# A change to a kernel

A Trainium2 kernel in Tile. Each change is traced through the code before it is run; then its result is given, and at the end why.

## The inputs

From the reference program:

~~~python
D_MODEL = 1024
BATCH = 1
SEQ = 1024
DEPTH = 1
CHUNK = 64
Q_BLOCK = 128
POOL_WINDOWS = (2, 4, 8, 16)
N_POOL_GROUPS = len(POOL_WINDOWS)
POOL_GROUP_DIM = D_MODEL // 8
POOL_DIM = N_POOL_GROUPS * POOL_GROUP_DIM
N_HEADS = 8
HEAD_DIM = D_MODEL // 16
V_HEAD_DIM = 2 * HEAD_DIM
QK_DIM = N_HEADS * 2 * HEAD_DIM
V_DIM = N_HEADS * V_HEAD_DIM
IN_DIM = POOL_DIM + 2 * QK_DIM + V_DIM
D_FF = 4 * D_MODEL
N_BRANCHES = 2
EPS = 1e-6
kernel_name = "hybrid_pool_diffattn_gated_encoder"
_drawn_inputs = setup_inputs
def setup_inputs(seed: int = 0) -> dict:
    key = jax.random.key(seed)
    ks = jax.random.split(key, 20)
    f32 = jnp.float32
    def nrm(k, shape, fan_in):
        return jax.random.normal(k, shape, f32) * (fan_in ** -0.5)
    def gain(k, shape):
        return 1.0 + 0.05 * jax.random.normal(k, shape, f32)
    return {
        "x": jax.random.normal(ks[0], (BATCH, SEQ, D_MODEL), f32),
        "g_mix": gain(ks[1], (DEPTH, D_MODEL)),
        "w_in": nrm(ks[2], (DEPTH, D_MODEL, IN_DIM), D_MODEL),
        "w_pool_grp": nrm(ks[3], (DEPTH, N_POOL_GROUPS, POOL_GROUP_DIM, POOL_GROUP_DIM), POOL_GROUP_DIM),
        "pool_scale": gain(ks[4], (DEPTH, POOL_DIM)),
        "g_q": gain(ks[5], (DEPTH, HEAD_DIM)),
        "g_k": gain(ks[6], (DEPTH, HEAD_DIM)),
        "lambda_qk": 0.1 * jax.random.normal(ks[7], (DEPTH, 4, HEAD_DIM), f32),
        "g_sub": gain(ks[8], (DEPTH, V_HEAD_DIM)),
        "w_branch_pool": nrm(ks[9], (DEPTH, POOL_DIM, D_MODEL), POOL_DIM),
        "w_branch_attn": nrm(ks[10], (DEPTH, V_DIM, D_MODEL), V_DIM),
        "w_gate": nrm(ks[11], (DEPTH, D_MODEL, N_BRANCHES * D_MODEL), D_MODEL),
        "b_gate": 0.01 * jax.random.normal(ks[12], (DEPTH, N_BRANCHES * D_MODEL), f32),
        "w_out": nrm(ks[13], (DEPTH, D_MODEL, D_MODEL), D_MODEL),
        "g_ffn": gain(ks[14], (DEPTH, D_MODEL)),
        "w_up": nrm(ks[15], (DEPTH, D_MODEL, D_FF), D_MODEL),
        "w_down": nrm(ks[16], (DEPTH, D_FF, D_MODEL), D_FF),
    }
def setup_inputs(seed=0):
    import zlib
    import numpy as np
    out = dict(_drawn_inputs(seed))
    spreads = {}
    factors = {'pool_scale': 2.671, 'g_q': 2.828, 'g_k': 2.782, 'g_sub': 2.739, 'b_gate': 8.0}
    for name, (base, spread) in spreads.items():
        noise = np.random.default_rng([zlib.crc32(name.encode()), seed]).standard_normal(out[name].shape)
        drawn = base * np.exp(spread * noise) if base else spread * noise
        out[name] = __import__('jax').numpy.asarray(drawn.astype(out[name].dtype))
    for name, factor in factors.items():
        out[name] = (out[name] * factor).astype(out[name].dtype)
    return out
~~~

## The kernel

This version passes the check below. Parts that the changes do not touch are left out, as marked.

~~~python
from contextlib import ExitStack, contextmanager, nullcontext
import concourse.bass as bass
import concourse.tile as tile
from concourse import mybir
from concourse.masks import make_identity
from concourse._compat import with_exitstack
F32 = mybir.dt.float32
F32R = mybir.dt.float32r
I32 = mybir.dt.int32
AF = mybir.ActivationFunctionType
ALU = mybir.AluOpType
AX = mybir.AxisListType
PSUM = bass.MemoryType.PSUM
DRAM = bass.MemoryType.DRAM
P = 128
S = 1024
D = 1024
NT = S // P
NK = D // P
# ... lines 20 to 23 left out
EPS = 1e-6
MASKED = 1.0e30
BIG = 3.0e38
LAMBDA_INIT = 0.2
N_U, N_W, N_RAW, N_V = 11, 8, 2, 6
N_FW, N_FR, N_FO = 4, 2, 2
N_Q, N_QN = 2, 3
N_Z, N_S, N_T, N_F = 2, 2, 2, 1
N_YU = 5
N_QKVW = 8 * H
NX = [-9, -9, -9, -9, 2, 2, 3, 3]
LX = [-2, -2, -2, -2, 0, 0, 1, 1]
FU = 170
N_W1, N_W2 = 9, 16
POOL_W = (3,)
# ... lines 39 to 51 stand in the diff
}
O_TAIL = "a0 70 n0 71 n1 72 n2 40 s0 n3 73 41 s1 42 t0 s2 43 t1 s3"
A_ROOM = {"1": 1, "2": 0, "6": 1, "5": 0, "3": 1, "7": 0, "4": 1}
N_OP, N_E1, N_E2, N_R1, N_R2 = 8, 11, 6, 4, 3
@with_exitstack
def encoder_kernel(
    ctx: ExitStack,
    tc: tile.TileContext,
    x: bass.AP,
    g_mix: bass.AP,
    w_in: bass.AP,
# ... lines 63 to 77 left out
):
    nc = tc.nc
    x, out = x[0], out[0]
    w_in, w_gate, w_out = w_in[0], w_gate[0], w_out[0]
# ... lines 82 to 84 left out
    dram = ctx.enter_context(tc.tile_pool(name="dram", bufs=1, space=DRAM))
    ops = ctx.enter_context(ExitStack())
    wpool = ops.enter_context(tc.tile_pool(name="wpool", bufs=1))
# ... lines 88 to 90 left out
    fwpool = mix.enter_context(tc.tile_pool(name="fwpool", bufs=N_FW))
# ... lines 92 to 94 left out
    fq = attn.enter_context(tc.tile_pool(name="fq", bufs=1))
    up = attn.enter_context(tc.tile_pool(name="up", bufs=N_U))
    ps_z = mix.enter_context(tc.tile_pool(name="ps_z", bufs=N_Z, space=PSUM))
    ps_f = mix.enter_context(tc.tile_pool(name="ps_f", bufs=N_F, space=PSUM))
    def pad(pool_, n):
        pool_.tile([P, n], F32, tag=f"pad{n}", name=f"pad{n}")
    pad(fq, 32)
    hcount = [0]
    def htile(shape, dt, name, th):
        if th == 0:
            hcount[0] += 1
        return (hp1 if th else hp0[(hcount[0] - 1) // 4 % 2]).tile(shape, dt, tag="H", name=name)
    def ut(shape, dt, name):
        return up.tile(shape, dt, tag="U", name=name)
    def raw(shape, name):
        return rpool.tile(shape, F32, tag="raw", name=name)
    def f(ap):
        return ap.bitcast(F32)
    def split(hi, lo, src, lo_eng=None):
        made = nc.scalar.copy(hi, src)
        (lo_eng or nc.vector).tensor_tensor(lo, src, f(hi), op=ALU.subtract)
        return made
    def mm3(ps, lhs_hi, lhs_lo, rhs_hi, rhs_lo, first, last, more=False):
        kw = {"skip_group_check": True} if more else {}
        nc.tensor.matmul(ps, lhs_hi, rhs_hi, start=first, stop=False, **kw)
        nc.tensor.matmul(ps, lhs_hi, rhs_lo, start=False, stop=False, **kw)
        return nc.tensor.matmul(ps, lhs_lo, rhs_hi, start=False, stop=last, **kw)
    wcount = [0]
    def wt(shape, name, dt=F32R):
        wcount[0] += 1
        if wcount[0] > N_QKVW and (wcount[0] - N_QKVW - 1) % (N_W + N_FW) >= N_W:
            return fw_tile(shape, name, dt)
        return w_tile(shape, name, (wcount[0] - 1 - (N_QKVW if wcount[0] > N_QKVW else 0)) % (N_W if wcount[0] <= N_QKVW else N_W + N_FW) // 4 % 2, dt)
    def w_tile(shape, name, i, dt=F32R):
        return wpool.tile(shape, dt, tag=f"W{int(i)}", name=name, bufs=N_W // 2)
    fwcount, fw_all = [0], [True]
    def fw_tile(shape, name, dt=F32R):
        n = fwcount[0]
        fwcount[0] += 1
        return fwpool.tile(shape, dt, tag="fT" if fw_all[0] and n // 2 % 2 else "fw", name=name, bufs=N_FW // 2)
    def fo_tile(name):
        return fp.tile([P, 528], F32, tag="fo", name=name, bufs=N_FO)
    def fr_tile(shape, name):
        return fp.tile(shape, F32, tag="fr", name=name, bufs=N_FR)
    def fu_tile(name):
        return fq.tile([P, S], F32, tag="fu", name=name)
    def load_cols(src, c0, name, nk=NK):
        rw = raw([P, nk, P], f"r{name}")
        nc.sync.dma_start(rw, src[0 : nk * P, c0 : c0 + P].rearrange("(kk p) c -> p kk c", p=P))
        ws = []
        for j in range(0, nk, 4):
            w = wt([P, 2, 4, P], f"w{name}_{j}")
            split(w[:, 0], w[:, 1], rw[:, j : j + 4, :], nc.gpsimd)
            ws.append(w)
        return ws
    def load_cols2(src, c0, name):
        rw = raw([P, 4, 2 * P], f"r{name}")
        nc.sync.dma_start(rw, src[0 : 4 * P, c0 : c0 + 2 * P].rearrange("(kk p) c -> p kk c", p=P))
        ws = []
        for j in range(2):
            w = wt([P, 2, 4, P], f"w{name}_{j}")
            split(w[:, 0], w[:, 1], rw[:, :, j * P : (j + 1) * P], nc.gpsimd)
            ws.append([w])
        return ws
    loads = {}
    def load_rows(src, r0, c0, name, tile_fn):
        rw = raw([P, 2, 512], f"r{name}")
        loads[name[:2]] = nc.sync.dma_start(rw, src[r0 : r0 + 2 * P, c0 : c0 + 512].rearrange("(kk p) c -> p kk c", p=P))
        ws = []
        for j in range(2):
            w = tile_fn([P, 2, 512], f"w{name}_{j}")
            split(w[:, 0], w[:, 1], rw[:, j, :], nc.gpsimd)
            ws.append(w)
        return ws
    def proj_T(ps, ws, rhs, th, nk=NK):
        for k in range(nk):
            w = ws[k // 4]
            r_hi, r_lo = rhs(k, th)
            mm3(ps, w[:, 0, k % 4, :], w[:, 1, k % 4, :], r_hi, r_lo, k == 0, k == nk - 1)
        return ps
    def load_split(src, r0, name, tile_fn, scale=None):
        rw = raw([P, S], f"r{name}") if scale is None else wt([P, S], f"r{name}", F32)
        nc.sync.dma_start(rw, src[r0 : r0 + P, :])
        if scale is not None:
            rbs, row = scale
            n = S // len(rbs)
            for i, rb in enumerate(rbs):
                js = slice(i * n, (i + 1) * n)
                nc.sync.dma_start(rb, row[js].partition_broadcast(P))
                nc.vector.scalar_tensor_tensor(rw[:, js], rw[:, js], gs, rb, op0=ALU.mult, op1=ALU.mult)
        ts = []
        for th in range(2):
            t = tile_fn([P, 2, 512], F32R, f"{name}_{th}", th)
            split(t[:, 0, :], t[:, 1, :], rw[:, th * 512 : (th + 1) * 512])
            ts.append(t)
        return ts
    def gate(gts, c):
        for gt, c0, c1 in gts:
            for th in range(c0 // 512, c1 // 512):
                nc.sync.dma_start(gt[:, th * 512 - c0 : th * 512 - c0 + 512], gd[c % NK][th if c < NK else 3 - th])
            nc.scalar.activation(gt, gt, AF.Sigmoid, bias=cols[:, c : c + 1], scale=1.0 if c < NK else -1.0)
    def whole(g):
        return [(g, 0, S)], [g[:, 0:512], g[:, 512:S]]
    def pair(t):
        return t[:, 0, :], t[:, 1, :]
    def branch_pool(d, ws, ps_fn):
        m = htile([P, S], F32, f"mp{d}", 1)
        for th in range(2):
            ps = proj_T(ps_fn(f"bp{d}_{th}"), ws, lambda k, th: pair(ypT[k][th]), th, nk=4)
            nc.scalar.copy(m[:, th * 512 : (th + 1) * 512], ps)
        mp.append(m)
# ... lines 206 to 218 left out
    g_cols = const.tile([P, NK], F32, name="g_cols")
    y_dram = dram.tile([D, S], F32, name="y_dram")
    r_dram = dram.tile([H, S], F32, name="r_dram")
    p_dram = dram.tile([POOLD, S], F32, name="p_dram")
    gd = [dram.tile([4, P, 512], F32, name=f"gd{c}") for c in range(NK)]
    gw_sum = {i: dram.tile([S // 2, D], F32, name=f"gw_sum{i}") for i in "1234"}
    h_dram = [[dram.tile([S // 2, 512], F32, name=f"h_dram{i}{j}") for j in range(2)] for i in range(2)]
    t2_dram = dram.tile([S // 2, 512], F32, name="t2_dram")
    yd = dram.tile([S, D], F32, name="yd")
    marks = {}
    def rsq(dst, ss, n, c):
        nc.vector.tensor_scalar(dst, ss, c, EPS, op0=ALU.mult, op1=ALU.add)
        marks["POOL"] = nc.gpsimd.tensor_tensor(dst, dst, mhalf[:, :n], op=ALU.pow).ins
    def norm_transpose(xt, gb, t, dst, hn, small, banks):
        th, c0 = t // 4, (t % 4) * P
# ... lines 234 to 237 left out
        for j in range(2):
            js = slice(j * 512, (j + 1) * 512)
            nc.vector.scalar_tensor_tensor(hn[:, js], xt[:, js], rs, gb[:, js], op0=ALU.mult, op1=ALU.mult)
            trp, trtag = banks[j % len(banks)]
            ps = trp.tile([P, 512], F32, tag=trtag, name=f"hps{t}_{j}")
            for i in range(4):
                k = 4 * j + i
                nc.tensor.transpose(ps[:, i * P : (i + 1) * P], hn[:, k * P : (k + 1) * P], identf)
            for i in range(2):
                kp = 2 * j + i
                src = ps[:, i * 256 : (i + 1) * 256].rearrange("p (a b) -> p a b", a=2)
                h_hi[t] = split(dst[kp, th, 0][:, :, c0 : c0 + P], dst[kp, th, 1][:, :, c0 : c0 + P], src)
    h_hi = {}
    def alloc_T(tile_fn, prefix, th):
        return {
            (kp, th, hl): tile_fn([P, 2, 512], F32R, f"{prefix}{kp}_{th}_{hl}", th)
# ... lines 254 to 270 stand in the diff
        pool, tag = (ps_f, "f") if nb[0] % 3 == 0 else (ps_z, "z")
        return pool.tile([P, 512], F32, tag=tag, name=name)
    def fill_bank(name):
        return ps_f.tile([P, 512], F32, tag="f", name=name)
    def fill_proj(ws, th, name, bank_fn=fill_bank):
        ps = bank_fn(name)
        for k in range(NK):
            w = ws[k // 4]
            mm3(
                ps, w[:, 0, k % 4, :], w[:, 1, k % 4, :],
# ... lines 281 to 293 stand in the diff
            nc.scalar.copy(u[:, th * 512 : (th + 1) * 512], ps)
            n0 = 16 * th
            src = u[:, 512 * th - n0 : 512 * (th + 1)]
            n = 512 + n0
            cur, sh = src, 1
            while sh < win:
                nxt = fo_tile(f"sum{g}_{th}_{sh}")
                nc.gpsimd.tensor_copy(nxt[:, 0:sh], cur[:, 0:sh])
                nc.vector.tensor_tensor(nxt[:, sh:n], cur[:, sh:n], cur[:, 0 : n - sh], op=ALU.add)
                cur = nxt
                sh *= 2
            e = 0
            if th == 0:
                e = win - 1
                nc.vector.tensor_tensor(cur[:, 0:e], cur[:, 0:e], inv[:, 0:e], op=ALU.mult)
                nc.vector.tensor_tensor(cur[:, 0:e], cur[:, 0:e], src[:, 0:e], op=ALU.subtract)
            e += n0
            nc.vector.scalar_tensor_tensor(
                cur[:, e:n], cur[:, e:n], 1.0 / win, src[:, e:n], op0=ALU.mult, op1=ALU.subtract
# ... lines 313 to 318 stand in the diff
            yp = fo_tile(f"yps{g}_{th}")
            nc.scalar.activation(yp[:, 0:512], ps, AF.Copy, scale=cols[:, 16 + g : 17 + g])
            nc.scalar.dma_start(p_dram[g * P : (g + 1) * P, th * 512 : (th + 1) * 512], yp[:, 0:512])
    def gate_sums(what):
        def wq(i, j):
            return w_gate[j * 512 : (j + 1) * 512, i * D : (i + 1) * D]
        n = int(what[1])
        if what[0] in "hi":
            kp, th = n // 2, n % 2
            dst = h_dram[kp // 2][th][kp % 2 * 256 : kp % 2 * 256 + 256, :].rearrange("(i p) c -> p i c", p=P)
            if what[0] == "i":
                with tc.issue_after(marks["POOL"]):
                    nc.gpsimd.dma_start(dst, f(hT[kp, th, 1]), accum_op=ALU.add)
# ... lines 332 to 373 stand in the diff
            "5": (gw_sum["1"], 0, c0), "6": (gw_sum["2"], 0, c0), "7": (gw_sum["3"], 0, c0),
# ... lines 375 to 430 stand in the diff
        ps_o = ph.enter_context(tc.tile_pool(name="ps_o", bufs=1, space=PSUM))
        ps_t = ph.enter_context(tc.tile_pool(name="ps_t", bufs=N_T, space=PSUM))
        def s1(shape, dt, name, tag, bufs=1):
            return sp.tile(shape, dt, tag=tag, name=name, bufs=bufs)
        xs = {}
        queued = {}
        in_turn = [True]
        @contextmanager
        def behind():
            with ExitStack() as stack:
                for ins in queued.values():
                    stack.enter_context(tc.issue_after(ins))
                yield
        def q(make, *args, **kw):
            if not in_turn[0]:
                return make(*args, **kw)
            with behind():
                done = make(*args, **kw)
            queued[done.ins.engine] = done.ins
            return done
        def utf(shape, name):
            return ut(shape, F32, name)
        def kv_tiles(h):
            K = [ut([P, 2, 512], F32R, f"K{h}_{i}") for i in range(2)]
            V = [ut([P, 4, 2, P], F32R, f"V{h}_{i}") for i in range(2)]
            KV[h] = (K, V)
        def load_x(t):
            xs[t] = htile([P, D], F32, f"x{t}", 1) if t < 2 else ut([P, D], F32, f"x{t}")
# ... lines 459 to 461 left out
        w_qkv = w_in[:, POOLD:].rearrange("(kk p) (s c) -> p kk s c", p=P, s=3)
        Wh = {}
        raws = {}
        def load_w(h, kp, raw_fn=raw):
            rw = raw_fn([P, 2, 384], f"rqkv{h}_{kp}")
            for i in range(2):
                q(
                    nc.sync.dma_start, rw[:, i, :].rearrange("p (s c) -> p s c", s=3),
                    w_qkv[:, 2 * kp + i, :, h * P : (h + 1) * P],
                )
            raws[h, kp] = rw
        def hn_tile(t):
            if t == 0:
                return htile([P, D], F32, "hn0", 1)
            return fu_tile(f"hn{t}") if FU >> t & 1 else ut([P, D], F32, f"hn{t}")
        def norm_x(t):
            if t % 4 == 0:
                hT.update(alloc_T(htile, "hT", t // 4))
            norm_transpose(xs.pop(t), gmb, t, hT, hn_tile(t), sp, [(ps_t, "tr"), (ps_s, "sc")])
        def split_w(h, kp, eng):
            rw = raws.pop((h, kp))
            for i in range(2):
                w = wt([P, 2, 384], f"wqkv{h}_{2 * kp + i}")
                split(w[:, 0, :], w[:, 1, :], rw[:, i, :], eng)
                Wh.setdefault(h, []).append(w)
        KV = {}
        hT = {}
# ... lines 489 to 496 left out
        def early(shape, name):
            return htile(shape, F32, name, 1)
        g_rows = early([NK, P], "g_rows")
# ... lines 500 to 513 left out
        hT.update(alloc_T(htile, "hT", 0))
        gmb = ut([P, D], F32, "gmb")
# ... lines 516 to 524 left out
        def scale(t):
            xt, hn, ss, s1_, rs = row[t]
            if t < 2:
                q(
                    dve.tensor_tensor_reduce, out=hn[:, 512:D], in0=xt[:, 512:D], in1=xt[:, 512:D],
                    scale=1.0, scalar=D * EPS, op0=ALU.mult, op1=ALU.add, accum_out=s1_,
# ... lines 531 to 533 left out
                q(dve.tensor_scalar, rs, s1_, ss, 1.0 / D, op0=ALU.add, op1=ALU.mult)
            else:
                q(dve.tensor_scalar, rs, ss, 1.0 / D, EPS, op0=ALU.mult, op1=ALU.add)
            if t == 0:
                q(dve.tensor_tensor, hn[:, 0:512], xt[:, 0:512], gmb[:, 0:512], op=ALU.mult)
            q(pol.tensor_tensor, rs, rs, mhalf[:, 0:1], op=ALU.pow)
        def scale_1():
            xt, hn, ss, s1_, rs = row[1]
            q(dve.tensor_scalar, rs, s1_, ss, 1.0 / D, op0=ALU.add, op1=ALU.mult)
            q(pol.tensor_tensor, rs, rs, mhalf[:, 0:1], op=ALU.pow)
        def turn(t, j):
            xt, hn, ss, s1_, rs = row[t]
            js = halves[j]
# ... lines 547 to 557 left out
        def split_h(t, kp, ps):
            src = ps[:, kp % 2 * 256 : (kp % 2 + 1) * 256].rearrange("p (a b) -> p a b", a=2)
            hi, lo = (hT[kp, 0, hl][:, :, t * P : (t + 1) * P] for hl in range(2))
            h_hi[t] = q(act.copy, hi, src)
            q(dve.tensor_tensor, lo, src, f(hi), op=ALU.subtract)
        def split_k(k, hi=True):
# ... lines 564 to 585 left out
        h0 = [turn(0, j) for j in range(2)]
# ... lines 587 to 599 left out
        h1 = [turn(1, 0)]
# ... lines 601 to 612 left out
        h2 = [turn(2, j) for j in range(2)]
# ... lines 614 to 618 left out
        rows = sp.tile([32, P], F32, name="rows")
# ... lines 620 to 641 left out
        def small_params():
            nc.vector.tensor_tensor(lp, lqk[:, 0:4:2, :], lqk[:, 1:4:2, :], op=ALU.mult)
            nc.vector.tensor_reduce(ls, lp, axis=AX.X, op=ALU.add)
            nc.scalar.activation(ls, ls, AF.Exp)
            nc.vector.scalar_tensor_tensor(
                nlam, ls[:, 1:2], -LAMBDA_INIT, ls[:, 0:1], op0=ALU.add, op1=ALU.subtract
# ... lines 648 to 650 left out
        nlam = sp.tile([P, 1], F32, name="nlam")
# ... lines 652 to 658 left out
        def head_start(h):
            kv_tiles(h)
            Zs[h] = sp.tile([P, 2, NT], F32, tag="Z", name=f"Z{h}", bufs=2)
# ... lines 662 to 665 left out
        def stage_qkv(h, t):
            th, c0 = t // 4, (t % 4) * P
            z = ps_z.tile([P, 512], F32, tag="z", name=f"z{h}_{t}")
            st[h, t] = {"z": z}
            for k in range(NK):
                l_hi = hT[k // 2, th, 0][:, k % 2, c0 : c0 + P]
                l_lo = hT[k // 2, th, 1][:, k % 2, c0 : c0 + P]
                w = Wh[h][k]
                mm3(z[:, 0:384], l_hi, l_lo, w[:, 0, :], w[:, 1, :], k == 0, k == NK - 1)
                yield
        def stage_prep(h, t):
# ... lines 677 to 680 left out
            nc.scalar.activation(
                sq[:, :, 0:HD], z[:, 0:256].rearrange("p (a b) -> p a b", a=4), AF.Square, scale=HD ** -0.5
            )
            nc.vector.tensor_reduce(ms, sq, axis=AX.X, op=ALU.add)
            marks["POOL"] = nc.gpsimd.tensor_tensor(ms, ms, mhalf[:, 0:4], op=ALU.pow).ins
            split(V[th][:, t % 4, 0, :], V[th][:, t % 4, 1, :], z[:, 256:384])
            qn = s1([P, 4, HD], F32, f"qn{h}_{t}", "qn", N_QN)
            nc.vector.tensor_tensor(
# ... lines 689 to 691 left out
                op=ALU.mult,
            )
            st[h, t] = {"qn": qn}
            yield
        def stage_qkT(h, t):
            th, c0 = t // 4, (t % 4) * P
            if t == 0:
                nc.gpsimd.tensor_scalar(gghs[h], gcol, -(2.0 ** (h + 1)), None, op0=ALU.mult)
# ... lines 700 to 710 left out
            c1 = c0 + 2 * P
            for m in range(2):
                own, other = halves[m], halves[1 - m]
                q, k = tr[own, 0 : 2 * P], tr[own, 2 * P : 4 * P]
                k_hi, q_hi = K[own, m, c0:c1], Q[own, m, 0, :]
                g = gghs[h][own]
                nc.scalar.activation(k_hi, k, AF.Copy, scale=g)
                nc.vector.scalar_tensor_tensor(K[other, m, c0:c1], k, g, f(k_hi), op0=ALU.mult, op1=ALU.subtract)
                nc.scalar.copy(q_hi, q)
                nc.vector.tensor_tensor(Q[other, m, 0, :], q, f(q_hi), op=ALU.subtract)
                nc.vector.tensor_tensor(Q[own, m, 1, :], q, f(q_hi), op=ALU.subtract)
                nc.scalar.copy(Q[other, m, 1, :], q)
            for j in range(2):
                st[h, t + j]["Q"] = Q[:, :, :, j * P : (j + 1) * P]
            yield
        def stage_scores(h, t):
            K, Q = KV[h][0], st[h, t]["Q"]
            n = (t + 1) * P
            if t < 4:
                sb = ut([P, 2, 512], F32, f"s{h}_{t}")
                s = [sb[:, 0, :], sb[:, 1, :]]
            else:
                s = [ut([P, S], F32, f"s{h}_{t}_{i}") for i in range(2)]
            nm = sp.tile([P, 2, 2], F32, tag="nm", name=f"nm{h}_{t}", bufs=3)
            Z = Zs[h]
            o0 = S - P - P * t
            for i in range(2):
                last = None
                for c in range(0, n, 512):
# ... lines 740 to 742 left out
                    dst = sc[:, 0:w]
                    if w == P:
                        rhs = rhs.unsqueeze(1).broadcast_to([P, 2, P])
                        dst = sc[:, 0 : 2 * P].rearrange("p (a b) -> p a b", a=2)
                    nc.tensor.matmul(dst, Q[:, i, 0, :], rhs, start=True, stop=False)
                    nc.tensor.matmul(dst, Q[:, i, 1, :], rhs, start=False, stop=True)
                    acc = nm[:, i, c // 512 : c // 512 + 1]
                    nc.vector.tensor_tensor_reduce(
                        out=s[i][:, c : c + w], in0=sc[:, 0:w], in1=dist[:, o0 + c : o0 + c + w],
                        scale=2.0 ** -(h + 1), scalar=BIG if last is None else last,
                        op0=ALU.add, op1=ALU.min, accum_out=acc,
                    )
# ... lines 755 to 768 stand in the diff
            if (h, t) == (H - 1, NT - 1):
                nc.vector.tensor_scalar(zero, Z[:, 1, t : t + 1], 0.0, None, op0=ALU.mult)
            st[h, t]["a"] = s[0]
            yield
        def new_AT(h, p):
            views, groups = {}, []
            for j in range(0, 2 * p + 2, 4):
                if 2 * p + 2 - j >= 4:
                    hi = ut([P, 4, 256], F32R, f"AT{h}_{p}_{j}h")
                    lo = ut([P, 4, 256], F32R, f"AT{h}_{p}_{j}l")
                else:
                    b = ut([P, 2, 2, 256], F32R, f"AT{h}_{p}_{j}")
                    hi, lo = b[:, 0], b[:, 1]
                groups.append((hi, lo))
                for i in range(min(4, 2 * p + 2 - j)):
                    views[j + i] = (hi[:, i, :], lo[:, i, :])
            for v in views[2 * p + 1]:
                nc.gpsimd.memset(f(v[:, 0:P]), 0.0)
            ATs[h, p] = (views, groups)
        def stage_aT(h, t):
# ... lines 789 to 791 left out
            groups = ATs[h, p][1]
            a = st[h, t]["a"]
            for j in range((t + 4) // 4):
# ... lines 795 to 801 left out
                hi, lo = groups[j]
                split(hi[:, 0:nb, qc : qc + P], lo[:, 0:nb, qc : qc + P], src)
                if j == (t + 4) // 4 - 1:
                    del st[h, t]
                yield
        def stage_pv(h, p):
            V, views = KV[h][1], ATs.pop((h, p))[0]
            po = ps_o.tile([P, 512], F32, tag="o", name=f"po{h}_{p}")
            nkt = 2 * p + 2
            for kt in range(nkt):
                v = V[kt // 4]
                mm3(
# ... lines 814 to 816 left out
                if kt % 2 and kt < nkt - 1:
                    yield
# ... lines 819 to 821 left out
            nc.scalar.copy(oS, po[:, 0:256])
# ... lines 823 to 826 left out
            split(oqs[:, 0, :], oqs[:, 1, :], oq)
            st[h, p, "o"] = (po, oq, oqs)
            yield
        def stage_ssq(h, p):
            po, oq, oqs = st.pop((h, p, "o"))
            nc.tensor.matmul(po[:, 256:512], ones, oqs[:, 0, :], start=True, stop=False)
            nc.tensor.matmul(po[:, 256:512], ones, oqs[:, 1, :], start=False, stop=True)
            for i in range(2):
                nc.vector.tensor_tensor_reduce(
                    out=oq[:, i * P : (i + 1) * P], in0=po[:, 256 + i * P : 256 + (i + 1) * P], in1=identf,
                    scale=1.0, scalar=0.0, op0=ALU.mult, op1=ALU.add,
                    accum_out=SS[h][:, 2 * p + i : 2 * p + i + 1],
                )
            yield
        def stage_norm(h):
# ... lines 842 to 844 left out
            nc.vector.tensor_tensor(r, SS[h], rz, op=ALU.mult)
            nc.vector.tensor_tensor(r, r, rz, op=ALU.mult)
            nc.vector.tensor_scalar(r, r, 1.0 / P, EPS, op0=ALU.mult, op1=ALU.add)
            nc.gpsimd.tensor_tensor(r, r, mhalf, op=ALU.pow)
            nc.gpsimd.tensor_tensor(r, r, rz, op=ALU.mult)
            tr = ps_t.tile([P, 512], F32, tag="tr", name=f"trr{h}")
            nc.tensor.transpose(tr[0:NT, 0:P], r, identf)
            rT = sp.tile([NT, P], F32, tag="rT", name=f"rT{h}")
            nc.scalar.copy(rT, tr[0:NT, 0:P])
            nc.scalar.dma_start(r_dram[h].rearrange("(t q) -> t q", q=P), rT)
            yield
# ... lines 856 to 859 left out
        def stage(w, g):
            h, t = divmod(g, NT)
            if w == "A":
                if t == 0:
                    head_start(h)
                yield from stage_qkv(h, t)
            elif w == "B":
                yield from stage_prep(h, t)
            elif w == "C" and t % 2:
                yield from stage_qkT(h, t - 1)
            elif w == "D":
                yield from stage_scores(h, t)
            elif w == "E":
                yield from stage_aT(h, t)
            elif w == "F" and t % 2:
                yield from stage_pv(h, t // 2)
            elif w == "H" and t % 2:
                yield from stage_ssq(h, t // 2)
            elif w == "R" and t == NT - 1:
                yield from stage_norm(h)
            elif w == "W" and t == 0 and h:
# ... lines 881 to 886 stand in the diff
                if LX[t] == g:
                    load_x(t)
            for t in range(1, NT):
                if NX[t] == g:
                    with tc.issue_after(h_hi[t - 2].ins) if t < 6 else nullcontext():
                        norm_x(t)
            if g == G_DIST:
                with behind():
                    distances()
            if g == G_COLS:
# ... lines 897 to 902 stand in the diff
                    i = g - tok[1]
                    gens[tok] = stage(tok[0], i) if 0 <= i < N else iter(())
                next(gens[tok], None)
            for gen in gens.values():
                for _ in gen:
                    pass
            while made < F_UNITS and made < (g - F_FROM) * F_PACE:
                made += next(units)
# ... lines 911 to 916 stand in the diff
        eng.tensor_tensor(out_, a, b, op=ALU.subtract)
    dve, pool = nc.vector, nc.gpsimd
    vpool = attn.enter_context(tc.tile_pool(name="vpool", bufs=N_V))
    pb = mix.enter_context(tc.tile_pool(name="pb", bufs=5, space=PSUM))
    nbank = [0]
    def vt(shape, dt, name):
        return vpool.tile(shape, dt, tag="V", name=name)
    def bank(name):
        nbank[0] += 1
        i = nbank[0] % 8
        if 1 <= i <= 3:
            return (ps_f if i == 3 else ps_z).tile([P, 512], F32, tag="f" if i == 3 else "z", name=name)
        return pb.tile([P, 512], F32, tag="b", name=name)
    def ypt_tile(shape, dt, name, th):
        return htile(shape, dt, name, 0)
    def yt_tile(d):
        fn = ut if d < N_YU else vt
        return lambda shape, dt, name, th: fn(shape, dt, name)
    def tmp(name):
        nbank[1] += 1
        return fr_tile([P, 512], name) if nbank[1] % 4 in (1, 2) else fo_tile(name)[:, 0:512]
    nbank.append(0)
# ... lines 939 to 941 left out
    w_sum = [dram.tile([S // 2, D], F32, name=f"w_sum{i}") for i in range(2)]
    def w_out_sums(d):
        b1, b2 = (vt([P, D], F32, f"wos{d}_{i}") for i in range(2))
        for i, b in enumerate((b1, b2)):
            nc.sync.dma_start(b, w_out[(d + 4 * i) * P : (d + 4 * i + 1) * P, :])
        (b11, b12), (b21, b22) = ((b[:, 0:512], b[:, 512:D]) for b in (b1, b2))
# ... lines 948 to 951 left out
        for i, b in enumerate((b1, b2)):
            nc.sync.dma_start(w_sum[i][d * P : (d + 1) * P, :], b)
    for d in range(NK):
        if d % 2 == 0 and d + 2 < NK:
            ws_bp[d + 2] = load_cols2(w_branch_pool, (d + 2) * P, f"bp{d + 2}")
        elif d > NK - 4:
# ... lines 958 to 962 left out
        if d % 4 < 2:
            rb = [fu_tile(f"rb{d}") if d % 2 else ut([P, S], F32, f"rb{d}")]
        else:
            rb = [tmp(f"rb{d}_{i}") for i in range(2)]
        yT.append(load_split(y_dram, d * P, f"yT{d}", yt_tile(d), (rb, r_dram[d])))
    def half(d, th):
        return mp[d][:, th * 512 : (th + 1) * 512]
    def a_set(j, d):
        t = hp0[A_ROOM[j]].tile([P, 2, 512], F32R, tag="H", name=f"A{j}_{d}")
        a_sets.setdefault(j, []).append(t)
        split(t[:, 0, :], t[:, 1, :], half(*A_RAW[j](d)))
    a_sets = {}
    for d in range(NK):
        if d + 2 < NK:
            ws_ba[d + 2] = load_cols(w_branch_attn, (d + 2) * P, f"ba{d + 2}")
        ws = ws_ba.pop(d)
        gp = [tmp(f"gp{d}_{th}") for th in range(2)]
        gate([(gp[0], 0, 512), (gp[1], 512, S)], d)
        for th in range(2):
            nc.vector.tensor_tensor(half(d, th), half(d, th), gp[th], op=ALU.mult)
        ga = fu_tile(f"ga{d}") if d % 2 else ut([P, S], F32, f"ga{d}")
        gate(whole(ga)[0], NK + d)
        for th in range(2):
            hs = slice(th * 512, (th + 1) * 512)
            ps = proj_T(bank(f"ba{d}_{th}"), ws, lambda k, th: pair(yT[k][th]), th)
            mg = tmp(f"mg{d}_{th}")
            nc.vector.tensor_tensor(mg, ps, ga[:, hs], op=ALU.mult)
            add(pool, half(d, th), mg, half(d, th))
            if th == 0:
                a_set("1" if d < 4 else "2", d % 4)
        if d >= 4:
            e = d - 4
            add(dve, half(e, 1), half(e, 1), half(d, 1))
# ... lines 996 to 998 left out
    def pool_of(stack, name, bufs, space=None, side=None):
        kw = {} if space is None else {"space": space}
        return stack.enter_context(
            tc.tile_pool(name=name, bufs=bufs, reuse_waits="tile", side=side, **kw)
# ... lines 1003 to 1007 left out
    pr1 = pool_of(hs, "pr1", N_R1, side="right")
    pr2 = [pool_of(hs, "pr20", 1, side="right")]
    nt = pool_of(norms, "nt", 1, side="right")
    py = [pool_of(norms, f"py{i}", 1, side="right") for i in range(4)]
    Bq = {
        q: tuple(nb_pool.tile([P, 4, 512], F32R, tag="h", name=f"B{q}{i}") for i in "hl")
# ... lines 1014 to 1022 left out
    def w_set(j):
        src, d0, dh = W_SRC[j]
        room = fw_tile if j in "67" else lambda shape, name: w_tile(shape, name, j not in "23")
        ws = []
# ... lines 1027 to 1029 left out
    def o_product(ps, j, t, ws):
        c0 = t * P
# ... lines 1032 to 1041 left out
    def b_split(q, c0, src, eng):
        hi, lo = Bq[q]
# ... lines 1044 to 1048 left out
        nc.scalar.activation(sq, src, AF.Square, accum_out=squares[t][:, j : j + 1])
    def norm_scale(t, src):
# ... lines 1051 to 1055 left out
        for j in range(2):
            js = slice(j * 512, (j + 1) * 512)
# ... lines 1058 to 1063 left out
        ps = [bank_fn(j, f"hb{t}_{j}") for j in range(2)]
# ... lines 1065 to 1094 left out
    ws = {j: w_set(j) for j in "12"}
# ... lines 1096 to 1105 left out
        ps = pb.tile([P, 512], F32, tag="b", name=f"oY{t}")
# ... lines 1107 to 1138 left out
    for step in O_TAIL.split():
# ... lines 1140 to 1167 left out
    by = pool_of(mlp_ps, "by", 1, PSUM)
    bm = pool_of(mlp_ps, "bm", 1, PSUM)
    bx = pool_of(mlp_ps, "bx", 1, PSUM)
    def ev(name, shape=(P, 512)):
        return e1.tile(list(shape), F32, tag="ev", name=name)
# ... lines 1173 to 1175 left out
    def second_half(t, after=None):
        c0 = (t - 4) * P
# ... lines 1178 to 1182 left out
        cs = slice(c0, c0 + P)
# ... lines 1184 to 1187 left out
    def combine(q):
        for t in range(4, NT):
            c0 = (t - 4) * P
# ... lines 1191 to 1202 left out
    NP = w_up.shape[1] // 256
# ... lines 1204 to 1207 left out
    SIDES = {
# ... lines 1209 to 1213 left out
    def u_product(ps, j, a):
        hi, lo = Bq[SIDES[j][1]]
# ... lines 1216 to 1227 left out
    def up_pair(p):
        cols_p = w_up[:, p * 2 * P : (p + 1) * 2 * P].rearrange("(kk p) (i c) -> i p kk c", p=P, i=2)
        def load(i, pool_):
            r = pool_.tile([P, NK, P], F32, tag="rw", name=f"wu{p}_{i}")
# ... lines 1232 to 1236 left out
        A = load(0, pr1)
# ... lines 1238 to 1249 left out
        def store(name, src, queue=nc.sync):
# ... lines 1251 to 1268 left out
        Z = zp.tile([P, 512], F32, tag=zt, name=f"Z{p}", bufs=zb)
# ... lines 1270 to 1297 left out
    pairs = [up_pair(p) for p in range(NP)]
# ... lines 1299 to 1303 left out
        for _ in range(2 - p):
# ... lines 1305 to 1325 left out
    for _ in pairs[0]:
# ... lines 1327 to 1335 left out
        for _ in pairs[p]:
# ... lines 1337 to 1352 left out
    def kept(tag, q):
# ... lines 1354 to 1356 left out
    def quarter(j, q, ab, dh):
        nraw[1] += j not in "1t"
        first = q % 4 < 2 if j == "1" else j != "t" and nraw[1] % 3 == 0
        r = prws[0 if first else 1].tile([P, 2, 512], F32, tag="rw", name=f"wd{j}_{q}_{ab}{dh}")
# ... lines 1361 to 1389 left out
    def operands(j, q):
# ... lines 1391 to 1394 left out
        for n, src, pool_ in (("u", ur, puo), ("w", second(j, q), pwo)):
            hi, lo = (pool_.tile([P, 2, 512], F32R, tag="op", name=f"{n}{j}_{q}{x}") for x in "hl")
# ... lines 1397 to 1466 left out
def kernel(**inputs):
# ... lines 1468 to 1474 left out
    for name in _INS:
        a = _np.ascontiguousarray(inputs[name])
        arrays[f"in_{name}_dram"] = a
        args.append(nc.dram_tensor(f"in_{name}_dram", a.shape, _mybir.dt.from_np(a.dtype), kind="ExternalInput").ap())
    for i, (shape, dtype) in enumerate(_OUTS):
        dt = _mybir.dt.from_np(_np.dtype(dtype))
        args.append(nc.dram_tensor(f"out_{i}_dram", shape, dt, kind="ExternalOutput").ap())
# ... lines 1482 to 1486 left out
~~~

## The check

Each version is built for the chip and then run in the instruction-level simulator with its race detector on. The run must end, and the outputs must be finite and agree with the reference within bounds. A version can fail by a data race, a semaphore race, a deadlock, NaN or inf, wrong values, a read of memory that it has not written, or a refusal by the build. The simulator fills memory that was never written with NaN and refuses most reads of bytes that still belong to an earlier tile. Tile gives a tile its slot at its first write; tiles of one tag take their slots in the order in which the code first writes them, while other ready work may be reordered; a deadlock over slots is found when the kernel is built.

## Change 1, to the kernel above

~~~diff
--- before.py
+++ after.py
@@ -39,13 +39,15 @@
 G_DIST, G_COLS = 3, 2
 O = "B1 C2 H7 D4 R8 E5 F6 W-2 A0"
 ORDER = [(w[0], int(w[1:])) for w in O.split()]
-F_FROM, F_PACE, F_UNITS = 4, 1.03, 62
-G_PLAN = "A A A U A U A U A U A A . tB B B B B B B B B . t6 6 6 6 6 6 6 6 6 . t4 4 4 4 4 4 4 4 4 . t7 7 7 7 7 7 7 7 7"
+F_FROM, F_PACE, F_UNITS = 4, 0.72, 42
+G_PLAN = "A U A U A U A U A A A A B B B B B B B B"
 G_SUMS = {
-    9: "h0", 10: "i0 c1", 11: "h1", 12: "i1 a10", 13: "a11", 14: "h2", 15: "i2 c2", 16: "h3", 17: "i3 c3", 18: "a20",
-    19: "a21", 20: "h4", 21: "i4 a30", 22: "a31", 23: "h5", 24: "i5 c4", 25: "h6", 26: "i6 a40", 27: "a41", 28: "h7", 29: "i7",
+    9: "h0 h1", 10: "i0 c10", 11: "i1 c11", 12: "h2 a10", 13: "i2 a11",
+    17: "h3 c20 c30", 18: "i3 c21 c31", 19: "h4 a20", 20: "i4 a21", 21: "h5 a30",
+    25: "i5 a31 c40", 26: "h6 c41", 27: "i6 a40", 28: "h7 a41", 29: "i7",
 }
-G_TO = {"1": (1, 4), "2": (0, 1), "6": (1, 4), "7": (2, 4), "5": (2, 3), "3": (1, 2), "4": (3, 4)}
+G_TO = {"1": (1, 4), "2": (0, 1), "5": (2, 3), "3": (1, 2)}
+T1_FROM, T_FROM = 41, 61
 A_RAW = {
     "1": lambda d: (d, 0), "2": lambda d: (d + 4, 0), "6": lambda d: (d, 0), "5": lambda d: (d, 1),
     "3": lambda d: (d + 4, 0), "7": lambda d: (d, 1), "4": lambda d: (d + 4, 1),
@@ -254,17 +256,6 @@
             for kp in range(NK // 2)
             for hl in range(2)
         }
-    def fill_w(src, c0, name):
-        ws = []
-        for j in range(2):
-            rw = fr_tile([P, 4, P], f"fr{name}_{j}")
-            nc.sync.dma_start(
-                rw, src[j * 512 : (j + 1) * 512, c0 : c0 + P].rearrange("(kk p) c -> p kk c", p=P)
-            )
-            w = fw_tile([P, 2, 4, P], f"fw{name}_{j}")
-            split(w[:, 0], w[:, 1], rw, nc.gpsimd)
-            ws.append(w)
-        return ws
     nb = [0]
     def spare_bank(name):
         nb[0] += 1
@@ -281,13 +272,10 @@
                 hT[k // 2, th, 0][:, k % 2, :], hT[k // 2, th, 1][:, k % 2, :], k == 0, k == NK - 1,
             )
         return ps
-    def pool_group(g):
+    def pool_group(g, ws):
         win = WINDOWS[g]
-        ws = fill_w(w_in, g * P, f"pool{g}")
         rg = fr_tile([P, P], f"rgrp{g}")
         nc.sync.dma_start(rg, w_pool_grp[g])
-        wg = fq.tile([P, 2, P], F32R, tag="wg", name=f"wgrp{g}")
-        split(wg[:, 0, :], wg[:, 1, :], rg, nc.gpsimd)
         u = fu_tile(f"u{g}")
         for th in range(2):
             ps = fill_proj(ws, th, f"u{g}_{th}")
@@ -313,6 +301,10 @@
             )
             m = fq.tile([P, 2, 512], F32R, tag="mx", name=f"mix{g}_{th}")
             split(m[:, 0, :], m[:, 1, :], cur[:, n0:n])
+            if th == 0:
+                wg = fq.tile([P, 2, P], F32R, tag="wg", name=f"wgrp{g}")
+                with held("ACT"):
+                    split(wg[:, 0, :], wg[:, 1, :], rg, nc.gpsimd)
             yield
             ps = ps_f.tile([P, 512], F32, tag="f", name=f"yp{g}_{th}")
             mm3(ps, wg[:, 0, :], wg[:, 1, :], m[:, 0, :], m[:, 1, :], True, True)
@@ -332,42 +324,74 @@
             else:
                 with tc.issue_after(marks["SP"]):
                     nc.sync.dma_start(dst, f(hT[kp, th, 0]))
-        elif what[0] == "c":
-            src = (None, wq(1, 0), gw_sum["1"], wq(1, 0), gw_sum["2"])[n]
-            with tc.issue_after(marks["SP"]):
-                nc.sync.dma_start(gw_sum[what[1]], src)
         else:
-            src = (None, wq(1, 1), wq(0, 0), wq(0, 0), wq(0, 1))[n]
+            pairs = {"c": (wq(1, 0), gw_sum["1"], wq(1, 0), gw_sum["2"]), "a": (wq(1, 1), wq(0, 0), wq(0, 0), wq(0, 1))}
             r = slice(int(what[2]) * 256, int(what[2]) * 256 + 256)
-            with tc.issue_after(marks["POOL"]):
-                nc.gpsimd.dma_start(gw_sum[what[1]][r, :], src[r, :], accum_op=ALU.add, max_dma_last_dim=1024)
+            dst, src = gw_sum[what[1]][r, :], pairs[what[0]][n - 1][r, :]
+            with tc.issue_after(marks["SP" if what[0] == "c" else "POOL"]):
+                if what[0] == "c":
+                    nc.sync.dma_start(dst, src)
+                else:
+                    nc.gpsimd.dma_start(dst, src, accum_op=ALU.add, max_dma_last_dim=1024)
     T = {}
-    def t_set(j):
+    def held(mark):
+        return tc.issue_after(marks[mark])
+    def t1_set():
+        rws = {}
+        for step in range(6):
+            k = step - 1
+            if 0 <= k < 4:
+                if k < 2:
+                    t = fq.tile([P, 2, 512], F32R, tag=("fu", "mx")[k], name=f"T5_{k}")
+                else:
+                    t = fwpool.tile([P, 2, 512], F32R, tag="fT", name=f"T5_{k}", bufs=N_FW // 2)
+                T["5", k] = t
+                rw = rws.pop(k)
+                a, b = rw[:, 0:512], rw[:, 512:S]
+                with held("DVE"):
+                    nc.vector.tensor_tensor(a, a, b, op=ALU.subtract)
+                nc.sync.dma_start(t2_dram[k * P : (k + 1) * P, :], a)
+                split(t[:, 0, :], t[:, 1, :], a)
+            if step < 4:
+                rw = rws[step] = raw([P, S], f"rT5_{step}")
+                for i in range(2):
+                    nc.sync.dma_start(rw[:, i * 512 : (i + 1) * 512], h_dram[0][i][step * P : (step + 1) * P, :])
+            if step == 5:
+                with held("POOL"):
+                    nc.gpsimd.dma_start(t2_dram, h_dram[1][1], accum_op=ALU.add, max_dma_last_dim=1024)
+            yield
+    def t_sets():
+        rws = []
         for k in range(4):
-            if k < 2:
-                t = fq.tile([P, 2, 512], F32R, tag=("fu", "mx")[k], name=f"T{j}_{k}")
-            else:
-                t = fwpool.tile([P, 2, 512], F32R, tag="fT", name=f"T{j}_{k}", bufs=N_FW // 2)
-            T[j, k] = t
             rows = slice(k * P, (k + 1) * P)
-            rw = raw([P, S], f"rT{j}_{k}")
-            a, b = rw[:, 0:512], rw[:, 512:S]
-            if j == "6":
-                nc.sync.dma_start(a, t2_dram[rows, :])
-            else:
-                sa, sb = {
-                    "5": (h_dram[0][0], h_dram[0][1]), "7": (h_dram[1][1], h_dram[0][1]), "4": (t2_dram, h_dram[1][0]),
-                }[j]
-                nc.sync.dma_start(a, sa[rows, :])
-                nc.sync.dma_start(b, sb[rows, :])
-                nc.vector.tensor_tensor(a, a, b, op=ALU.subtract)
-            if j == "5":
-                nc.sync.dma_start(t2_dram[rows, :], a)
-            split(t[:, 0, :], t[:, 1, :], a)
-        if j == "5":
-            nc.gpsimd.dma_start(t2_dram, h_dram[1][1], accum_op=ALU.add, max_dma_last_dim=1024)
+            for srcs in ((t2_dram, h_dram[1][0]), (h_dram[1][1], h_dram[0][1])):
+                rw = htile([P, S], F32, f"rT{k}", 0)
+                for i in range(2):
+                    nc.sync.dma_start(rw[:, i * 512 : (i + 1) * 512], srcs[i][rows, :])
+                rws.append(rw)
+        for _ in range(3):
+            yield
+        for j in "674":
+            for k in range(4):
+                if j == "7":
+                    t = w_tile([P, 2, 512], f"T{j}_{k}", 1)
+                else:
+                    t = htile([P, 2, 512], F32R, f"T{j}_{k}", 1)
+                T[j, k] = t
+                hi, lo = t[:, 0, :], t[:, 1, :]
+                rw = rws[2 * k + (j == "7")]
+                a, b = rw[:, 0:512], rw[:, 512:S]
+                with held("DVE"):
+                    if j == "6":
+                        with held("ACT"):
+                            nc.scalar.activation(hi, a, AF.Copy, scale=-1.0)
+                        nc.vector.scalar_tensor_tensor(lo, a, -1.0, f(hi), op0=ALU.mult, op1=ALU.subtract)
+                    else:
+                        nc.vector.tensor_tensor(b, a, b, op=ALU.subtract)
+                        split(hi, lo, b)
+            yield
     g_unit, in_tail = [0], [False]
-    def gate_weights(j, c):
+    def gate_raw(j, c, make):
         c0 = c * P
         src, r0, c0 = {
             "1": (w_gate, 0, c0), "2": (w_gate, 512, c0), "4": (w_gate, 512, D + c0), "3": (gw_sum["4"], 0, c0),
@@ -375,56 +399,103 @@
         }[j]
         n = g_unit[0]
         g_unit[0] += 1
-        rw = fr_tile([P, 4, P], f"frg{j}_{c}")
+        rw = make([P, 4, P], f"frg{j}_{c}")
         with ExitStack() as later:
-            if n < 6:
+            if n < 4:
                 later.enter_context(tc.issue_after(h_hi[n // 2 + 2].ins))
                 later.enter_context(tc.issue_after(loads["x3"].ins))
             marks["SP"] = nc.sync.dma_start(rw, src[r0 : r0 + 512, c0 : c0 + P].rearrange("(kk p) c -> p kk c", p=P)).ins
-            w = fw_tile([P, 2, 4, P], f"fwg{j}_{c}")
-            split(w[:, 0], w[:, 1], rw, nc.gpsimd)
-        return w
-    def gate_unit(js, c):
-        ws = [gate_weights(j, c) for j in js]
-        ps = (spare_bank if in_tail[0] else fill_bank)(f"g{js}_{c}")
-        for n, (j, w) in enumerate(zip(js, ws)):
-            for k in range(4):
-                if j in "123":
-                    b = [hT[k // 2 + 2 * (j != "1"), int(j == "3"), hl][:, k % 2, :] for hl in range(2)]
-                else:
-                    b = pair(T[j, k])
-                mm3(ps, w[:, 0, k, :], w[:, 1, k, :], *b, k == 0 and n == 0, k == 3, n > 0)
+        return rw
+    def gate_matmuls(ps, j, w, first):
+        for k in range(4):
+            if j in "123":
+                b = [hT[k // 2 + 2 * (j != "1"), int(j == "3"), hl][:, k % 2, :] for hl in range(2)]
+            else:
+                b = pair(T[j, k])
+            mm3(ps, w[:, 0, k, :], w[:, 1, k, :], *b, k == 0 and first, k == 3, not first)
+    def load_unit(w, c):
+        if w == "U":
+            rws = []
+            for j in range(2):
+                rw = fr_tile([P, 4, P], f"frpool{c}_{j}")
+                marks["SP"] = nc.sync.dma_start(
+                    rw, w_in[j * 512 : (j + 1) * 512, c * P : (c + 1) * P].rearrange("(kk p) c -> p kk c", p=P)
+                ).ins
+                rws.append(rw)
+            return rws
+        return [gate_raw(j, c, fr_tile) for j in {"A": "12", "B": "53"}[w]]
+    def split_unit(w, c, rws):
+        ws = []
+        for i, rw in enumerate(rws):
+            wt_ = fw_tile([P, 2, 4, P], f"fw{w}{c}_{i}")
+            with held("ACT") if "ACT" in marks else nullcontext():
+                split(wt_[:, 0], wt_[:, 1], rw, nc.gpsimd)
+            ws.append(wt_)
+        return ws
+    def gate_unit(w, c, ws):
+        ps = (spare_bank if in_tail[0] else fill_bank)(f"g{w}_{c}")
+        for n, (j, wj) in enumerate(zip({"A": "12", "B": "53"}[w], ws)):
+            gate_matmuls(ps, j, wj, n == 0)
             fo = fo_tile(f"go{j}_{c}")
-            if j == "6":
-                nc.scalar.activation(fo[:, 0:512], ps, AF.Copy, scale=-1.0)
-            else:
-                nc.scalar.copy(fo[:, 0:512], ps)
+            nc.scalar.copy(fo[:, 0:512], ps)
             q0, q1 = G_TO[j]
             dst = gd[c][q0:q1].rearrange("q p t -> p q t")
             from_ = fo[:, 0:512].unsqueeze(1).broadcast_to([P, q1 - q0, 512])
-            if j in "12":
+            if w == "A":
                 nc.scalar.dma_start(dst, from_)
             else:
                 nc.gpsimd.dma_start(dst, from_, accum_op=ALU.add)
     def fillers():
-        turn, groups = {}, 0
+        units, turn = [], {}
         for w in G_PLAN.split():
-            if w[0] == "t":
-                fw_all[0] = False
-                t_set(w[1].replace("B", "5"))
-            elif w == ".":
-                yield 1
-            elif w == "U":
-                for _ in pool_group(groups):
+            units.append((w, turn.setdefault(w, 0)))
+            turn[w] += 1
+        nxt = load_unit(*units[0])
+        for i, (w, c) in enumerate(units):
+            fw_all[0] = i < units.index(("B", 0)) - 4
+            ws = split_unit(w, c, nxt)
+            def ahead():
+                return load_unit(*units[i + 1]) if i + 1 < len(units) else None
+            if w == "U":
+                gen = pool_group(c, ws)
+                next(gen)
+                yield 2
+                nxt = ahead()
+                for _ in gen:
                     yield 2
-                groups += 1
             else:
-                js = {"A": "12", "B": "53"}.get(w, w)
-                gate_unit(js, turn.setdefault(w, 0))
-                turn[w] += 1
-                yield len(js)
-        fw_all[0] = True
-        fwcount[0] = 0
+                nxt = ahead()
+                gate_unit(w, c, ws)
+                yield 2
+    def last_gates():
+        nw = [0]
+        def raw_tile(shape, name):
+            if nw[0] % 4 < 2:
+                return fr_tile(shape, name)
+            return fo_tile(name)[:, 0:512].rearrange("p (a b) -> p a b", a=4)
+        def weights(j, c):
+            rw = gate_raw(j, c, raw_tile)
+            nw[0] += 1
+            w = (w_tile if nw[0] % 6 < 4 else lambda s, n, i: fwpool.tile(s, F32R, tag="fw", name=n, bufs=N_FW // 2))(
+                [P, 2, 4, P], f"w{j}_{c}", 0
+            )
+            split(w[:, 0], w[:, 1], rw, nc.gpsimd)
+            return w
+        for c0 in range(0, NK, 2):
+            cs = (c0, c0 + 1)
+            ps = {c: spare_bank(f"gX_{c}") for c in cs}
+            kept = {}
+            for c in cs:
+                b2, b1 = ut([P, 2, 512], F32, f"gk{c}"), ut([P, 512], F32, f"gl{c}")
+                nc.sync.dma_start(b2, gd[c][1:3].rearrange("q p t -> p q t"))
+                nc.sync.dma_start(b1, gd[c][3])
+                kept[c] = {"6": b2[:, 0, :], "7": b2[:, 1, :], "4": b1}
+            for j in "674":
+                for c in cs:
+                    gate_matmuls(ps[c], j, weights(j, c), j == "6")
+                    k = kept[c][j]
+                    nc.vector.tensor_tensor(k, ps[c], k, op=ALU.add)
+                    nc.scalar.dma_start(gd[c]["674".index(j) + 1], k)
     with ExitStack() as ph:
         sp = ph.enter_context(tc.tile_pool(name="sp", bufs=1))
         ps_s = ph.enter_context(tc.tile_pool(name="ps_s", bufs=N_S, space=PSUM))
@@ -755,14 +826,16 @@
                     last = acc
                     if c + 512 < n:
                         yield
-                nc.scalar.activation(
+                marks["ACT"] = nc.scalar.activation(
                     s[i][:, 0:n], s[i][:, 0:n], AF.Exp, bias=last, scale=-1.0, accum_out=Z[:, i, t : t + 1]
-                )
+                ).ins
                 if i == 0:
                     yield
             cf = sp.tile([P, 1], F32, tag="cf", name=f"cf{h}_{t}", bufs=3)
             nc.vector.reciprocal(cf, Z[:, 1, t : t + 1])
-            nc.vector.scalar_tensor_tensor(cf, cf, Z[:, 0, t : t + 1], nlam, op0=ALU.mult, op1=ALU.mult)
+            marks["DVE"] = nc.vector.scalar_tensor_tensor(
+                cf, cf, Z[:, 0, t : t + 1], nlam, op0=ALU.mult, op1=ALU.mult
+            ).ins
             nc.vector.scalar_tensor_tensor(
                 s[0][:, 0:n], s[1][:, 0:n], cf, s[0][:, 0:n], op0=ALU.mult, op1=ALU.add
             )
@@ -881,6 +954,7 @@
                 for kp in range(NK // 2):
                     load_w(h, kp)
                     split_w(h, kp, nc.gpsimd)
+        t1_prep, t_prep = t1_set(), t_sets()
         units, made = fillers(), 0
         for g in range(-2, N + 10):
             for t in range(4, NT):
@@ -897,6 +971,10 @@
                 columns()
             for what in G_SUMS.get(g, "").split():
                 gate_sums(what)
+            if g >= T1_FROM:
+                next(t1_prep, None)
+            if T_FROM <= g < T_FROM + 5:
+                next(t_prep, None)
             gens = {}
             for tok in ORDER:
                 if tok not in gens:
@@ -911,6 +989,10 @@
         in_tail[0] = True
         for _ in units:
             pass
+        for _ in t_prep:
+            pass
+        last_gates()
+        fw_all[0], fwcount[0] = True, 0
     def add(eng, out_, a, b):
         eng.tensor_tensor(out_, a, b, op=ALU.add)
     def sub(eng, out_, a, b):
~~~

### Trace

1. Hunks in order.
 - Constants: `F_PACE` 0.72, `F_UNITS` 42, 20-unit `G_PLAN`, halved `c`/`a` sums, `T1_FROM` 41, `T_FROM` 61.
 - `fill_w` goes; `pool_group` takes `ws`; the `wg` split moves behind the `th == 0` mix, under `held("ACT")`.
 - `gate_sums`: half-height copies into `gw_sum`.
 - `t_set` becomes `t1_set` (tags raw, fu, mx, fT) and `t_sets` (hp0, hp1, W1).
 - `gate_raw`, `gate_matmuls`, `load_unit`, `split_unit`, `gate_unit`, and `fillers` with one unit loaded ahead (fr, fw, fT, fo).
 - `last_gates`: banks z/f, U tiles, W0 and fw weights, rows 1 to 3 of `gd`.
 - Marks "ACT" and "DVE"; the calls in the g loop and the tail.

2. Sums. c1 copies `wq(1, 0)` at g=10, 11; a1 adds `wq(1, 1)` at 12, 13. c2 reads `gw_sum["1"]` at 17, 18, a2 follows at 19, 20. c3 at 17, 18 and a3 at 21, 25. c4 reads `gw_sum["2"]` at 25, 26, after a21 at 20; a4 at 27, 28. Index `n - 1` gives the old sources. Each accumulating DMA follows its copy in the program on other queues. The Trainium skill's DMA page says that queue order does not order such DMAs; Tile tracks the DRAM tile and emits the wait. `h1` at g=9 reads hT th=1, normalised at g=2, 3. `marks["SP"]` exists from g=5, the first `next(units)`.

3. Unit counts. U yields twice at 2 each, so 4; four U give 16, eight A 16, eight B 16: 48 in all. `made` stops at 42, leaving three B units for the tail. U3's second yield comes at about g=35 and its last matmuls at g=38. B0 runs when 32 < (g-4)*0.72, at g=49.

4. Is `marks["ACT"]` set before `pool_group` demands it? D4 runs scores at g=4; the first U comes after g=5. `split_unit` tests for it besides. All marks point to earlier instructions, so no edge runs backwards.

5. fr, two slots, in a U unit: two weight raws are split, `rg` takes one slot, and the `wg` split reads it before the first yield. Only then does `ahead()` write two new raws. Could the second raw block on `rg`? Its reader is already in the program, so no circle forms. For A and B the splits come before `ahead()`. `gate_raw` with n<4 uses `h_hi[2]` and `h_hi[3]`, both present.

6. fw/fT. `fw_all` is true for i<8 (B0 sits at index 12). Two tiles per unit: A takes fw, U takes fT. From unit 8 on all are fw. T5_2 and T5_3 are written at g=44, 45 in fT; U3's weights were last read by g=38. T5_0 in "fu" at g=42 follows u3; T5_1 in "mx" at g=43 follows U3's last mix read.

7. raw, two slots. `rws[k]` is held from one g to the next, g=41 to 45. `load_w` for the next head runs at g=8h-2, thus 38, 46 and 54. At g=46 no T raw is held, so the two users never overlap. B0 at g=49 finds T5_0..3. `t2_dram` gets `h_dram[1][1]` added at g=46, and its first reader is at g=61.

8. hp0 in `t_sets`. `hcount` stands at 8 after hT; eight `rT` tiles make it 16: four in hp0[0], four in hp0[1], each 4 KiB like the hT tiles. The last th=0 reads are `stage_qkv(7, 3)` at g=59 and the A units, done by about g=48. At g=61 nothing still needs those bytes. Later `ypt_tile` calls continue with the same parity. The two tiles per k share a name; the Trainium skill does not say that names matter, and tags fix the slots.

9. hp1. Steps: loads at g=61, waits at 62 and 63, T6 at 64, T7 at 65, T4 in the tail. T6 needs four slots of hp1. QKV reads of th=1 end at g=63. The three tail B units still read `hT[k // 2 + 2, 1]`, kp 2 and 3. Does T6 then block on them? kp 0 and 1 hold four tiles (hi, lo each), free after g=63, exactly T6's count. T4 takes four more after `for _ in units`, when B is finished. The bufs of hp1 are in left-out lines; eight hT tiles must have fitted at once. T7 goes to W1, four slots, whose head 7 weights end at g=63; W for h=8 does not run because 64 is outside N.

10. Values. Formerly 6 gave minus the product with `t2`, added to rows 1..3, 7 to 2..3, and 4 to row 3. Now T6 = -t2: hi by Copy with scale -1, lo = -a - hi. T7 = h11 - h01 and T4 = t2 - h10, from `rws[2 * k]`, whose half `a` stays intact because the difference goes to `b`. PSUM accumulates 6, then 6+7, then 6+7+4; `kept` rows 1, 2, 3 get these, stored at `index(j) + 1` = 1, 2, 3. The sums agree. "12" and "53" keep their old rows.

11. Banks of `last_gates`. Tail B uses nb 1, 2, 3; pairs then take z z, f z, z f, z z. Two live banks always fit in z=2 and f=1. First matmul `start` only for j=="6" and k==0, full 512 columns, each c in its own bank, which meets the zero-region rule of the Trainium skill's PSUM page. The DVE read between groups and the next accumulation are ordered by Tile's bank tracking. DVE takes one PSUM input and one SBUF input, which is legal; the result goes to SBUF.

12. Slots of `last_gates`. Raws alternate two fr, two fo; `fo[:, 0:512]` rearranges to [P,4,128]. Weights: `nw % 6 < 4` goes to W0 (four), the rest to fw (two); each is split and used at once. gk and gl take four U tiles per pair, 4 KiB and 2 KiB, in slots shared by 11 and empty of head tiles. The `gd` reads come after the earlier scalar stores and Pool accumulations to the same DRAM tile, hence waited for. No wider tile or new tag appears, so space does not grow.

13. Tail. `fw_all` and `fwcount` are reset after `last_gates`; later fT tiles wait for T5_2/3, read last by B7. mp tiles in hp1 and ypT in hp0 come later as far as is printed; the lines that call them are partly left out.

14. Forecast: no fault was found. The riskiest access is T6 into hp1 at g=64 while three B units still read kp 2 and 3; the four tiles of kp 0 and 1, last read at g=63, together with T4 placed after `for _ in units`, close it. The version should pass, with some doubt over hp1's unseen size.

Verdict before the run: it passes the check (chance of passing: 82 in 100).

### Result

The version passed the check. It also gave the right result on a Trainium2 chip.

## Why change 1 passed

A near version deadlocked:

~~~text
DeadlockException: Deadlock detected!
Tile wu3_1_10822 (needed by I-10823, InstDMACopy from kernel.py::1316) is waiting for a slot of tag 'rw' of pool 'pr20' (bufs=1); all of that tag's slots are held by wu0_1_10360.
Tile wo7_2_0_9795 (needed by I-9796, InstTensorCopy from kernel.py::116) is waiting for a slot of tag 'fw' of pool 'fwpool' (bufs=2); all of that tag's slots are held by wo7_0_0_9787, wo7_0_1_9790.
Tile AS2_0_10596 (needed by I-10597, InstTensorCopy from kernel.py::116) is waiting for a slot of tag 'W1' of pool 'wpool' (bufs=4); all of that tag's slots are held by wo4_0_0_9815, wo4_0_1_9818, wo4_2_0_9823, wo4_2_1_9826.
[cut]
~~~

From that version to this one:

~~~diff
--- before.py
+++ after.py
@@ -453,5 +453,5 @@
         nxt = load_unit(*units[0])
         for i, (w, c) in enumerate(units):
-            fw_all[0] = i < units.index(("B", 0)) - 2
+            fw_all[0] = i < units.index(("B", 0)) - 4
             ws = split_unit(w, c, nxt)
             def ahead():
@@ -993,4 +993,5 @@
             pass
         last_gates()
+        fw_all[0], fwcount[0] = True, 0
     def add(eng, out_, a, b):
         eng.tensor_tensor(out_, a, b, op=ALU.add)
~~~

The fragile place is the flag `fw_all`, which outlives the gate units. `fillers` now sets it False from unit 8 on, so that `fw_tile` leaves tag "fT" to `T5_2` and `T5_3`. Later code uses the same `fw_tile`: `wt` sends four tiles of every twelve there, and `w_set` has `room = fw_tile if j in "67"`. With the flag True, `n // 2 % 2` sends two tiles to "fw" and two to "fT", two slots each. `fw_all[0], fwcount[0] = True, 0` after `last_gates()` restores that. The kernel before the change did it at the end of `fillers`.

The near version lacks the line. Its message fits: `wo7_2_0` waits for tag 'fw' (bufs=2), held by `wo7_0_0` and `wo7_0_1`, and "fT" is not offered. In the order of this code, set 7 needs more than two tiles live. The waits of `AS2_0` on 'W1' and of `wu3_1` on 'rw' are likely consequences; the message is cut.

The other line that differs, `- 2` against `- 4`, only moves the two weight tiles of unit 9 from tag "fT" to "fw"; that unit runs at g=41, before `T5_2` at g=44, and the line leaves the flag False at the end in both versions. Of the two values that the added line sets, only the flag matters here: `fillers` made 20 × 2 = 40 tiles, a multiple of four, so the parity already matched; setting the count alone is not run. The rule, that all live tiles of a tag must fit its slots, comes from the message and the code.

The trace in hindsight. Steps 6 and 13 came nearest: step 13 names the reset and says later "fT" tiles wait for `T5_2/3`, but never asks what happens if the flag stays False, and step 14 puts the main risk at T6 instead. The recounts hold: 48 units of work, 42 before the tail, three B units left, B0 at g=49, `T5_2` at g=44, banks z z, f z, z f, z z. Steps 9 and 14 rested on the unseen size of `hp1`, and step 13 on left-out callers; the pass settles that this build finds slots. The right result on the chip supports the algebra of step 10 there too.

To carry over. When a change moves or rewrites a generator that sets a shared flag steering which pool tag a tile helper uses, find where the flag is restored and count the live tiles of the later callers against the slots of the tag or tags that the flag gives them.
